# A change to a kernel

A Trainium2 kernel in Tile. Each change is traced through the code before it is run; then its result is given, and at the end why.

## The inputs

From the reference program:

~~~python
D_MODEL = 1024
BATCH = 1
SEQ = 512
DEPTH = 1
DEC_BATCH = 1
DEC_SEQ = 32
PAST_LEN = 256
CHUNK = 64
N_META = 16
D_FF = 2816
D_CONV = 1024
CONV_WIDTH = 3
N_HEADS = 16
QK_NOPE = 64
QK_ROPE = 32
QK_DIM = QK_NOPE + QK_ROPE
V_HEAD = 64
Q_LORA = 384
KV_LORA = 128
ROPE_THETA = 10000.0
RMS_EPS = 1e-6
Q_BLOCK = 128
NEG_INF = -1e30
COL_SIZES = (D_CONV, D_CONV, D_CONV, Q_LORA, KV_LORA, QK_ROPE, D_MODEL, D_MODEL)
D_IN_ALL = sum(COL_SIZES)
kernel_name = "hybrid_shortconv_mla_macaron_stream_step"
_drawn_inputs = setup_inputs
def setup_inputs(seed: int = 0) -> dict:
    key = jax.random.key(seed)
    ks = jax.random.split(key, 32)
    f32 = jnp.float32
    def nrm(k, shape, scale):
        return jax.random.normal(k, shape, f32) * scale
    def gain(k, dim):
        return 1.0 + 0.02 * jax.random.normal(k, (DEPTH, dim), f32)
    return {
        "x_prompt": nrm(ks[0], (BATCH, SEQ, D_MODEL), 1.0),
        "x_sample": nrm(ks[1], (DEC_BATCH, DEC_SEQ, D_MODEL), 1.0),
        "cache_conv": nrm(ks[2], (DEPTH, DEC_BATCH, CONV_WIDTH - 1, D_CONV), 1.0),
        "cache_kv_latent": nrm(ks[3], (DEPTH, DEC_BATCH, PAST_LEN, KV_LORA), 1.0),
        "cache_k_rope": nrm(ks[4], (DEPTH, DEC_BATCH, PAST_LEN, QK_ROPE), 1.0),
        "meta_tokens": nrm(ks[5], (N_META, D_MODEL), 1.0),
        "ffn1_norm": gain(ks[6], D_MODEL),
        "ffn1_w_gate": nrm(ks[7], (DEPTH, D_MODEL, D_FF), D_MODEL ** -0.5),
        "ffn1_w_up": nrm(ks[8], (DEPTH, D_MODEL, D_FF), D_MODEL ** -0.5),
        "ffn1_w_down": nrm(ks[9], (DEPTH, D_FF, D_MODEL), D_FF ** -0.5),
        "mix_norm": gain(ks[10], D_MODEL),
        "w_in_all": nrm(ks[11], (DEPTH, D_MODEL, D_IN_ALL), D_MODEL ** -0.5),
        "conv_w": nrm(ks[12], (DEPTH, CONV_WIDTH, D_CONV), CONV_WIDTH ** -0.5),
        "w_conv_out": nrm(ks[13], (DEPTH, D_CONV, D_MODEL), D_CONV ** -0.5),
        "q_a_norm": gain(ks[14], Q_LORA),
        "w_uq": nrm(ks[15], (DEPTH, Q_LORA, N_HEADS * QK_DIM), Q_LORA ** -0.5),
        "kv_a_norm": gain(ks[16], KV_LORA),
        "w_ukv": nrm(ks[17], (DEPTH, KV_LORA, N_HEADS * (QK_NOPE + V_HEAD)), KV_LORA ** -0.5),
        "q_norm": gain(ks[18], QK_DIM),
        "k_norm": gain(ks[19], QK_DIM),
        "w_mla_out": nrm(ks[20], (DEPTH, N_HEADS * V_HEAD, D_MODEL), (N_HEADS * V_HEAD) ** -0.5),
        "w_out_all": nrm(ks[21], (DEPTH, D_MODEL, D_MODEL), D_MODEL ** -0.5),
        "ffn2_norm": gain(ks[22], D_MODEL),
        "ffn2_w_gate": nrm(ks[23], (DEPTH, D_MODEL, D_FF), D_MODEL ** -0.5),
        "ffn2_w_up": nrm(ks[24], (DEPTH, D_MODEL, D_FF), D_MODEL ** -0.5),
        "ffn2_w_down": nrm(ks[25], (DEPTH, D_FF, D_MODEL), D_FF ** -0.5),
    }
def setup_inputs(seed=0):
    import zlib
    import numpy as np
    out = dict(_drawn_inputs(seed))
    spreads = {}
    factors = {'ffn1_norm': 4.803,
     'q_a_norm': 8.0,
     'kv_a_norm': 2.746,
     'q_norm': 8.0,
     'k_norm': 8.0,
     'ffn2_norm': 7.95,
     'cache_conv': 3.876}
    for name, (base, spread) in spreads.items():
        noise = np.random.default_rng([zlib.crc32(name.encode()), seed]).standard_normal(out[name].shape)
        drawn = base * np.exp(spread * noise) if base else spread * noise
        out[name] = __import__('jax').numpy.asarray(drawn.astype(out[name].dtype))
    for name, factor in factors.items():
        out[name] = (out[name] * factor).astype(out[name].dtype)
    return out
~~~

## The kernel

This version passes the check below. Parts that the changes do not touch are left out, as marked.

~~~python
from contextlib import ExitStack
from functools import partial
from itertools import chain
import numpy as np
import concourse.bacc as bacc
import concourse.bass as bass
import concourse.tile as tile
from concourse import mybir
from concourse._compat import with_exitstack
from concourse.bass_utils import run_bass_kernel_spmd
from concourse.masks import make_identity
F32 = mybir.dt.float32
F32R = mybir.dt.float32r
I32 = mybir.dt.int32
AF = mybir.ActivationFunctionType
ALU = mybir.AluOpType
AX = mybir.AxisListType
PSUM = bass.MemoryType.PSUM
DRAM = bass.MemoryType.DRAM
P = 128
D = 1024
KD = D // P
META, SAMP, SEQ, PAST = 16, 32, 512, 256
MS = META + SAMP
T = MS + SEQ
L = SAMP + SEQ
FF = 2816
NF = FF // P
HEADS, NOPE, ROPE, QK, VD = 16, 64, 32, 96, 64
HALF = ROPE // 2
QLORA, KVL = 384, 128
KQ = QLORA // P
EPS = 1e-6
CHUNK = 64
NOSYNC = mybir.DependencyInfo(mybir.DependencyClass.NoSync, mybir.DependencyReason.DATA)
NQ = SEQ // P
G = 4
NG = HEADS // G
OB, OC, OV = 0, D, 2 * D
OQ = 3 * D
OKV = OQ + QLORA
OGC = OKV + KVL + ROPE
OGM = OGC + D
KEYS = PAST + SAMP + META + SEQ
KP = PAST + SAMP
QP = 32
QW = QP + SAMP + SEQ
NEG = -1e30
WMAX = KD * P
OUT_ORDER = (0, 4, 1, 5, 2, 6, 3, 7)
class Pieces:
    def __init__(self, engine):
        self.engine = engine
# ... lines 54 to 57 left out
        def pieces(out, a, b):
            n = out.shape[1]
            step = max(1, 256 // int(np.prod(out.shape[2:])))
            count = -(-n // step)
            cuts = [n * j // count for j in range(count + 1)]
            for lo, hi in zip(cuts, cuts[1:]):
                last = op(out[:, lo:hi], a[:, lo:hi], b[:, lo:hi])
            return last
        return pieces
@with_exitstack
def encoder_step(ctx: ExitStack, tc: tile.TileContext, i, o):
    nc = tc.nc
    V, S, PE, GP = nc.vector, nc.scalar, nc.tensor, Pieces(nc.gpsimd)
    def dma(out, in_):
        return nc.sync.dma_start(out, in_)
    def f(ap):
        return ap.bitcast(F32)
    gp = ctx.enter_context(tc.tile_pool(name="glob", bufs=1))
    wp = ctx.enter_context(tc.tile_pool(name="wts", bufs=3))
    dp = ctx.enter_context(tc.tile_pool(name="spill", bufs=1, space=DRAM))
    ident = gp.tile([P, P], F32, tag="ident", name="ident")
    make_identity(nc, ident)
    ones = gp.tile([P, 1], F32, tag="ones", name="ones")
    GP.memset(ones, 1.0)
    cT = gp.tile([P, 72], F32, tag="cT", name="cT")
    gkv = gp.tile([P, KVL], F32, tag="gkv", name="gkv")
    cs = gp.tile([P, 5, 2, HALF], F32, tag="cs", name="cs")
    xh = gp.tile([P, KD, T], F32R, tag="xh", name="xh")
    xl = gp.tile([P, KD, T], F32R, tag="xl", name="xl")
    r1 = gp.tile([P, 5], F32, tag="r1", name="r1")
    r2 = gp.tile([P, 5], F32, tag="r2", name="r2")
    r3 = gp.tile([P, 5], F32, tag="r3", name="r3")
    gqk = gp.tile([P, 2], F32, tag="gqk", name="gqk")
    y_dram = dp.tile([KD, P, T], F32, tag="y_dram", name="y_dram")
    cy_dram = dp.tile([KD, P, L], F32, tag="cy_dram", name="cy_dram")
    gt_dram = dp.tile([2 * KD, P, L], F32, tag="gt_dram", name="gt_dram")
    cb_dram = dp.tile([KD, P, L], F32, tag="cb_dram", name="cb_dram")
    at_dram = dp.tile([KD, P, L], F32, tag="at_dram", name="at_dram")
    G1, GM, G2, GQA, CW, CC = 0, 8, 16, 24, 27, 51
    highs = []
    def split(hi, lo, src, E=None):
        a = S.copy(hi, src)
        highs.append(a)
        return a, (E or V).tensor_sub(lo, src, f(hi))
    def load(srcs, tiles=None, E=None):
        raw, hi, lo = tiles or (
            wp.tile([P, WMAX], F32, tag="wr", name="wr", bufs=2),
            wp.tile([P, WMAX], F32R, tag="wh", name="wh", bufs=3),
            wp.tile([P, WMAX], F32R, tag="wl", name="wl", bufs=3),
# ... lines 107 to 124 left out
    def load_early(ws, rows):
        tiles = [
            [wp.tile([P, WMAX], d, tag=t, name=t, bufs=b) for d, t, b in (
# ... lines 128 to 140 left out
    def mm3(out, a, b, start, stop, onto=False):
        first = PE.matmul(out, a[0], b[0], start=start, stop=False, skip_group_check=onto)
        PE.matmul(out, a[0], b[1], start=False, stop=False, skip_group_check=onto)
        PE.matmul(out, a[1], b[0], start=False, stop=stop, skip_group_check=onto)
        return first
    def at_k(ops, k, cols=slice(None)):
        return ops[0][:, k, cols], ops[1][:, k, cols]
    def rsqrt(pool, out, v, tag):
        sh = list(v.shape)
        a = pool.tile(sh, F32, tag=tag + "a", name=tag + "a")
        b = pool.tile(sh, F32, tag=tag + "b", name=tag + "b")
        V.tensor_scalar(
            out.bitcast(I32), v.bitcast(I32), -0.5, 1597463007.0, op0=ALU.mult, op1=ALU.add
        )
        for _ in range(3):
            V.tensor_mul(a, out, out)
            V.scalar_tensor_tensor(b, a, -0.5, v, op0=ALU.mult, op1=ALU.mult)
            V.scalar_tensor_tensor(out, b, 1.5, out, op0=ALU.add, op1=ALU.mult)
# ... lines 159 to 171 left out
    def halves(ap, lo=0):
        return ap[:, lo:].rearrange("p (h n) -> p h n", n=(T - lo) // 2)
    def summed(pool, gain, lo, y):
        n = (T - lo) // 2
        KH = KD // 2
        xsh = pool.tile([P, KH, 4, n], F32R, tag="xsh", name="xsh")
        xsl = pool.tile([P, KH, 4, n], F32R, tag="xsl", name="xsl")
        def gates():
            return pool.tile([P, 2, 2 * n], F32, tag="tg", name="tg", bufs=3)
        def combine(k, after=None):
# ... lines 182 to 197 left out
            if after:
                for x in made:
                    tc.add_manual_dep(x.ins, after.ins.name, NOSYNC, reason="later")
            return made[-1]
        return gates, (xsh, xsl), [partial(combine, k) for k in range(KH)]
    def ffn(pool, acc, one, wg, wu, wd, lo, y, R, w0, sums, before, done, finale=None):
        n = (T - lo) // 2
        N2 = 2 * n
        KH = KD // 2
        HW = KH * P
# ... lines 208 to 212 left out
        def pair_tiles(p):
            if p not in a:
                a[p] = [
                    pool.tile([P, 2, N2], F32R, tag=t, name=t, bufs=3) for t in ("ah", "al")
                ]
            return a[p]
        def rows():
            return pool.tile([P, N2], F32, tag="tu", name="tu", bufs=2)
        def two(ap):
            return ap.rearrange("p (h n) -> p h n", n=n)
# ... lines 223 to 258 left out
        def moving(what):
            if what < 4:
                return lambda k: (xsh[:, k, what], xsl[:, k, what])
            k0, q = ((0, 0), (KH, 0), (KH, 1))[what - 4]
            return lambda k: at_k(xs, k0 + k, cols[q])
        X1, X2, X3, X4, B11, B21, B22 = (moving(j) for j in range(7))
        def fetch(w, p):
            c0 = 2 * p * P
            raw = [
                wp.tile([P, WMAX], F32, tag="wr", name="wr", bufs=2),
                pool.tile([P, WMAX], F32, tag="wq", name="wq", bufs=2),
# ... lines 270 to 278 left out
        def operands(raw, after=None):
            def parts(*args):
                views, made = halved(*args)
                steps.extend(made)
                return views
            steps = []
            a11, a12, a21, a22 = (t[:, h * HW : (h + 1) * HW] for t in raw for h in range(2))
            sums = [pool.tile([P, 2 * HW], F32, tag="ws", name="ws", bufs=2) for _ in range(2)]
            s1, s3, s2, s4 = (t[:, h * HW : (h + 1) * HW] for t in sums for h in range(2))
            A = parts(raw[0], wp, "w", 3)
            steps.append(V.tensor_add(s1, a21, a22))
            steps.append(V.tensor_add(s3, a21, a11))
            B = parts(sums[0], pool, "y", 3)
# ... lines 292 to 295 left out
            if after:
                for j, x in enumerate(steps):
                    tc.add_manual_dep(x.ins, after[j > 1].ins.name, NOSYNC, reason="later")
            return views
        def halved(src, where, tag, bufs):
            hi, lo = (
                where.tile(list(src.shape), F32R, tag=tag + t, name=tag + t, bufs=bufs)
                for t in "hl"
            )
            made = split(hi, lo, src)
            return [
                [t[:, h * HW : (h + 1) * HW].rearrange("p (k c) -> p k c", c=P) for t in (hi, lo)]
                for h in range(src.shape[1] // HW)
            ], made
        def product(out, w, x, first=True):
            for k in range(KH):
                mm = mm3(out, at_k(w, k), x(k), first and k == 0, k == KH - 1, not first)
            return mm
        def kept(src):
            t = pool.tile([P, n], F32, tag="kept", name="kept", bufs=4)
            S.copy(t, src)
            return t
        def job(p, ops, finish, into):
# ... lines 319 to 332 left out
            u3 = pool.tile([P, n], F32, tag="kept", name="kept", bufs=4)
# ... lines 334 to 342 left out
        def plain_job(p, w, finish, into):
            out = into()
            for j in range(2):
                ops = load([w[:, (2 * p + j) * P : (2 * p + j + 1) * P]])
                ps = acc()
                for k in range(KD):
                    for q in range(2):
                        mm3(ps[:, q, :n], at_k(ops, k), at_k(xs, k, cols[q]), k == 0, k == KD - 1)
                S.copy(two(out(j)), ps[:, :, :n])
                yield
            finish()
            yield
        G = {}
        def gate_job(p, ops):
            def into():
                G[p] = gates()
                return lambda j: G[p][:, j]
            def finish():
                g = G[p]
                V.tensor_mul(g, g, R[:, None, lo:].to_broadcast([P, 2, N2]))
                S.activation(g, g, AF.Silu)
            return job(p, ops, finish, into) if ops else plain_job(p, wg, finish, into)
        def up_job(p, ops):
            u = []
            def into():
                u.extend(rows() for _ in range(2))
                return lambda j: u[j]
            def finish():
                ah, al = pair_tiles(p)
                for j in range(2):
                    V.tensor_mul(u[j], u[j], G[p][:, j])
                    split(ah[:, j], al[:, j], u[j], V if p == NF // 2 - 1 else GP)
            return job(p, ops, finish, into)
        def down(pairs, last):
# ... lines 377 to 380 left out
            def weights(m):
                ws[m // group] = load([wd[r0 : r0 + nf * P, m * P : (m + group) * P]])
            def open_(m):
                if m and m % group == 0:
                    weights(m)
                return acc()
            def part(ps, m, j0, j1, behind=None):
                w = ws[m // group]
                mc = slice((m % group) * P, (m % group + 1) * P)
                for j in range(j0, j1):
                    ah, al = a[pairs[j // 2]]
                    for q in range(2):
# ... lines 393 to 397 left out
                        if behind and j == j0:
                            tc.add_manual_dep(mm.ins, behind.ins.name, NOSYNC, reason="later")
            def close(ps, m):
                t = two(rows())
                V.scalar_tensor_tensor(t, ps[:, :, :n], 0.5, Rv, op0=ALU.mult, op1=ALU.mult)
                V.tensor_add(halves(y[:, m], lo), halves(y[:, m], lo), t)
                if last:
                    done(m)
# ... lines 406 to 459 left out
        for x, (make, w, p) in enumerate(jobs):
# ... lines 461 to 471 left out
            if x + 1 < len(jobs):
                ops = operands(raws[x + 1], combine and x == 0 and made[-2:])
                if "u3" in G:
                    tc.add_manual_dep(made_hi[0].ins, G["u3"].ins.name, NOSYNC, reason="later")
            if x + 2 < len(jobs):
                raws.append(fetch(*jobs[x + 2][1:]))
            if d:
# ... lines 479 to 481 left out
                for _ in d:
                    pass
            if make is up_job:
                ready = next((c for c in chunks if c[-1] == p), ready)
# ... lines 486 to 489 left out
        for _ in d:
            pass
    def gained(m, ysrc, gain, lo, sq, tmp):
        g = cT[:, gain + m : gain + m + 1]
        S.activation(xh[:, m, lo:], ysrc, AF.Identity, scale=g)
        made = V.scalar_tensor_tensor(
            xl[:, m, lo:], ysrc, g, f(xh[:, m, lo:]), op0=ALU.mult, op1=ALU.subtract
        )
        if m == 0:
            GP.tensor_mul(sq[:, lo:], ysrc, ysrc)
        else:
            GP.tensor_mul(tmp[:, lo:], ysrc, ysrc)
            GP.tensor_add(sq[:, lo:], sq[:, lo:], tmp[:, lo:])
        return made
    def token_rstd(pool, ps, sq, rstd, meta):
        ms = pool.tile([P, 5], F32, tag="ms", name="ms")
# ... lines 506 to 511 left out
        if meta:
            sqm = pool.tile([P, MS], F32, tag="sqm", name="sqm")
# ... lines 514 to 522 left out
    R1 = gp.tile([P, T], F32, tag="R", name="R1", bufs=2)
    R2 = gp.tile([P, T], F32, tag="R", name="R2", bufs=2)
    kvt = gp.tile([P, 5, KVL + ROPE], F32, tag="kvt", name="kvt")
    with ExitStack() as es:
        pool = es.enter_context(tc.tile_pool(name="ffn1", bufs=1, reuse_waits="tile"))
        y = pool.tile([P, KD, T], F32, tag="y", name="y")
        craw = pool.tile([P, P], F32, tag="craw", name="craw")
        qkr = pool.tile([2, QK], F32, tag="qkr", name="qkr")
        xp = pool.tile([P, 4, D], F32, tag="xsh", name="xp")
        xm = pool.tile([P, D], F32, tag="xsl", name="xm")
        ss = pool.tile([P, 5], F32, tag="ss", name="ss")
        ms1 = pool.tile([P, 5], F32, tag="ms", name="ms1")
        wg, wu, wd = (i[f"ffn1_w_{x}"][0] for x in ("gate", "up", "down"))
        psum1 = es.enter_context(tc.tile_pool(name="ps1", bufs=2, space=PSUM, reuse_waits="tile"))
        def acc():
            return psum1.tile([P, 2, 512], F32, tag="acc", name="acc")
        with tc.tile_pool(name="ps0", bufs=4, space=PSUM, reuse_waits="tile") as psum:
            def px():
                return psum.tile([P, 512], F32, tag="px", name="px")
            def rows(src, r, n):
                dma(craw[r : r + n], src)
            rows(i["ffn1_norm"].rearrange("o (k p) -> (o k) p", p=P), G1, 8)
            def first_rows(c0, c1):
                dma(xm[META:MS, c0:c1], i["x_sample"][0, :, c0:c1])
                dma(xm[:META, c0:c1], i["meta_tokens"][:, c0:c1])
                for t in range(2):
                    dma(xp[:, t, c0:c1], i["x_prompt"][0, t * P : (t + 1) * P, c0:c1])
# ... lines 550 to 577 left out
            for t, step in enumerate((3, 5, 8, 10, 6)):
                junk = pool.tile([P, D], F32, tag="tg", name="junk", bufs=3)
# ... lines 580 to 582 left out
                tc.add_manual_dep(x.ins, steps[step].ins.name, NOSYNC, reason="later")
            V.tensor_scalar(ms1, ss, 1.0 / D, EPS, op0=ALU.mult, op1=ALU.add)
            rsqrt(pool, r1, ms1, "nr")
        psum2 = es.enter_context(tc.tile_pool(name="ps1b", bufs=1, space=PSUM, reuse_waits="tile"))
        def one(tag):
            return psum2.tile([P, 512], F32, tag=tag, name=tag, bufs=2 if tag == "b" else 1)
# ... lines 589 to 611 left out
        def done(m):
            if m == 0:
                late["yms"] = pool.tile([P, KD, MS], F32, tag="zh", name="yms")
                late["sq"] = pool.tile([P, T], F32, tag="xsl", name="sq")
                late["tmp"] = pool.tile([P, T], F32, tag="tg", name="sqt", bufs=3)
                late["wkv"] = pool.tile([P, KD, KVL + ROPE], F32, tag="xsh", name="wkv")
# ... lines 618 to 623 left out
            if m == KD - 2:
                dma(wkv, i["w_in_all"][0, :, OKV:OGC].rearrange("(k p) c -> p k c", p=P))
                for k in range(KD):
                    x = V.tensor_scalar_mul(wkv[:, k], wkv[:, k], cT[:, GM + k : GM + k + 1])
                    tc.add_manual_dep(x.ins, made.ins.name, NOSYNC, reason="later")
# ... lines 629 to 648 left out
    early = es_early.enter_context(
        tc.tile_pool(name="early", bufs=1, side="right", reuse_waits="tile")
    )
    es_back = ctx.enter_context(ExitStack())
    with ExitStack() as es:
        pool = es.enter_context(tc.tile_pool(name="mix", bufs=1, reuse_waits="tile"))
        psum = es.enter_context(tc.tile_pool(name="ps2", bufs=2, space=PSUM, reuse_waits="tile"))
        def bank(tag):
            return psum.tile([P, 512], F32, tag=tag, name=tag)
        NL = L // 2
        KR = QK + 4
        MR = 96
        qh = early.tile([P, KQ, L], F32R, tag="qh", name="qh")
        ql = early.tile([P, KQ, L], F32R, tag="ql", name="ql")
        sqw = early.tile([P, 5 * G * QK], F32, tag="sqw", name="sqw")
        kvh = early.tile([P, 7 * P], F32R, tag="kvh", name="kvh")
        kvl = early.tile([P, 7 * P], F32R, tag="kvl", name="kvl")
        RR = early.tile([P, T], F32, tag="RR", name="RR")
        kpe = early.tile([P, 7, ROPE], F32, tag="kpe", name="kpe")
        sqq = early.tile([P, L], F32, tag="c1", name="sqq")
        NC = (T - META + 4) // 2
        EX = SEQ + 2 + SAMP + 2
        ext = early.tile([P, EX], F32, tag="ext", name="ext")
        cv = early.tile([P, EX - 2], F32, tag="cv", name="cv")
        rt = [early.tile([P, 5 * G * HALF], F32, tag=f"rt{j}", name="rt") for j in range(4)]
        pc = early.tile([P, 2, KVL], F32, tag="sqk", name="pc")
# ... lines 675 to 714 left out
        sk = pool.tile([P, 5], F32, tag="sk", name="sk")
        rk5 = pool.tile([P, 5], F32, tag="rk5", name="rk5")
# ... lines 717 to 725 left out
        ssr = pool.tile([P, 7], F32, tag="ssr", name="ssr")
        sqr = pool.tile([P, 7, ROPE], F32, tag="sqr", name="sqr")
# ... lines 728 to 749 left out
        kTh = pool.tile([P, KEYS], F32R, tag="kTh", name="kTh")
        kTl = pool.tile([P, KEYS], F32R, tag="kTl", name="kTl")
        qTh = pool.tile([P, QW], F32R, tag="qTh", name="qTh")
        qTl = pool.tile([P, QW], F32R, tag="qTl", name="qTl")
        NV = [META + (t + 1) * P for t in range(NQ)]
        PO = [sum(NV[:t]) for t in range(NQ)]
        pws = [pool.tile([P, sum(NV)], F32, tag=f"pw{j}", name="pw") for j in range(2)]
        NT = [512 - j * P for j in range(NQ)]
        pTh = [pool.tile([P, n], F32R, tag=f"pTh{j}", name="pTh") for j, n in enumerate(NT)]
        pTl = [pool.tile([P, n], F32R, tag=f"pTl{j}", name="pTl") for j, n in enumerate(NT)]
        pM = pool.tile([MR, 512], F32R, tag="pM", name="pM")
        NS = 2 * SAMP
        sTh = pool.tile([P, 3, NS], F32R, tag="sTh", name="sTh")
        sTl = pool.tile([P, 3, NS], F32R, tag="sTl", name="sTl")
        cm = pool.tile([P, KEYS + QW], F32, tag="K", name="cm", bufs=2)[QK:KR]
# ... lines 765 to 771 left out
        gs = pool.tile([P, 1], F32, tag="gs", name="gs")
# ... lines 773 to 775 left out
        ncv = pool.tile([P, 4, KD], F32, tag="ncv", name="ncv")
        C0 = META - 4
        st = {}
        def win(c):
            return i["w_in_all"][0, :, c : c + P]
        def w_mla(m):
            return i["w_mla_out"][0, :, m * P : (m + 1) * P]
        def conv_c(c):
            def use(q, ps, x):
                if q == 0:
                    st["c1"] = early.tile([P, 2 * NC], F32, tag="c1", name="c1")
                V.tensor_mul(st["c1"][:, q * NC : (q + 1) * NC], ps, RR[:, x])
            return win(OC + c * P), C0, NC, use
# ... lines 789 to 793 left out
                        ext[:, SEQ + 2 : SEQ + 4],
                        cT[:, CC : CC + 16].rearrange("p (j k) -> p j k", k=KD)[:, :, c],
                    )
                    V.tensor_mul(ext[:, :2], ps[:, 2:4], c1[:, 2:4])
                    V.tensor_mul(ext[:, SEQ + 4 :], ps[:, 4 : 4 + SAMP], c1[:, 4 : 4 + SAMP])
                    V.tensor_mul(ext[:, 2 : 2 + NC - 36], ps[:, 36:], c1[:, 36:NC])
                    return
                V.tensor_mul(ext[:, 2 + NC - 36 : 2 + SEQ], ps, c1[:, NC:])
                GP.tensor_copy(ncv[:, 0:2, c], ext[:, SEQ : SEQ + 2])
                GP.tensor_copy(ncv[:, 2:4, c], ext[:, EX - 2 : EX])
                taps = [cT[:, CW + 8 * j + c : CW + 8 * j + c + 1] for j in range(3)]
                S.activation(cv, ext[:, : EX - 2], AF.Identity, scale=taps[0])
                tap = c1[:, : EX - 2]
                for j in (1, 2):
                    S.activation(tap, ext[:, j : j + EX - 2], AF.Identity, scale=taps[j])
                    GP.tensor_add(cv, cv, tap)
            return win(OV + c * P), C0, NC, use
        def conv_b(c):
            def use(q, ps, x):
                if q == 0:
                    st["b1"] = pool.tile([P, L], F32, tag="b1", name="b1")
                b1 = st["b1"]
                V.tensor_mul(b1[:, q * NL : (q + 1) * NL], ps, R2[:, x])
                if q == 1:
                    GP.tensor_mul(b1[:, :SAMP], b1[:, :SAMP], cv[:, SEQ + 2 :])
                    GP.tensor_mul(b1[:, SAMP:], b1[:, SAMP:], cv[:, :SEQ])
                    dma(cy_dram[c], b1)
            return win(OB + c * P), META, NL, use
        def spilled(w, dst, scaled):
            def use(q, ps, x):
                if q == 0:
                    st["b1"] = pool.tile([P, L], F32, tag="b1", name="b1")
                b1 = st["b1"][:, q * NL : (q + 1) * NL]
                if scaled:
                    V.tensor_mul(b1, ps, R2[:, x])
                else:
                    S.copy(b1, ps)
                if q == 1:
                    dma(dst, st["b1"])
            return w, META, NL, use
        def stream():
            units = []
            for c in range(KD):
                units += [conv_c(c), conv_v(c), conv_b(c)]
            units += [spilled(win(OGC + m * P), gt_dram[m], True) for m in range(2 * KD)]
            units += [
                spilled(i["w_conv_out"][0, :, m * P : (m + 1) * P], cb_dram[m], False)
                for m in range(KD)
            ]
            block = lambda u: load([u[0]], E=GP)
            w = block(units[0])
            for n, (_, lo, wd, use) in enumerate(units):
                if n == 5 * KD:
                    for k in range(KD):
                        raw = early.tile([P, L], F32, tag=("c1", "cv", "ext")[k % 3], name="raw")
                        dma(raw, cy_dram[k])
                        split(xh[:, k, META:], xl[:, k, META:], raw)
                for q in range(2):
                    ps = bank("f")[:, :wd]
                    x = slice(lo + q * wd, lo + (q + 1) * wd)
                    for k in range(KD):
                        mm3(ps, at_k(w, k), at_k((xh, xl), k, x), k == 0, k == KD - 1)
                        if (q, k) == (0, 3) and n + 1 < len(units):
                            nxt = block(units[n + 1])
                        yield 0.345
                    use(q, ps, x)
                done_units.append(n)
                w = nxt
        def first_outs():
            for m in range(AHEAD):
                w = load([w_mla(m)[: (KD - 1) * P]], E=GP)
                if m == 0:
                    t = psum.tile([P, 2, 512], F32, tag="s", name="s", bufs=1)
                    ps = [t[:, q, :NL] for q in range(2)]
                else:
                    ps = [bank("acc" if m == 1 else "f")[:, :NL] for q in range(2)]
                outs.append(ps)
                for k in range(KD - 1):
                    for q in range(2):
                        x = slice(q * NL, (q + 1) * NL)
                        x = mm3(ps[q], at_k(w, k), at_k((vh, vl), k, x), k == 0, False)
                        if k == 0 and m:
                            behind(x, turned[NQ if m > 1 else 0])
                        yield 0.345
        def last_outs():
            for m, ps in sorted(enumerate(outs), key=lambda x: x[0] < 2):
                for q in range(2):
                    x = slice(q * NL, (q + 1) * NL)
                    mm3(ps[q], at_k(w_last, 0, slice(m * P, (m + 1) * P)), at_k((vh, vl), KD - 1, x), False, True)
                    V.tensor_mul(gates[m][:, x], ps[q], gates[m][:, x])
                V.tensor_add(gates[m], gates[m], convs[m])
        def behind(x, y):
            tc.add_manual_dep(x.ins, y.ins.name, NOSYNC, reason="later")
        AHEAD = 3
        outs = []
        done_units = []
        filler = chain(stream(), first_outs())
        debt = [0.0]
        def fill(us):
            debt[0] += us
            while debt[0] > 0:
                t = next(filler, None)
                if t is None:
                    return
                debt[0] -= t
        def expand_kv(pr, us):
            kw = load(
                [i["w_ukv"][0, :, pr * 2 * P : (pr + 1) * 2 * P]],
                [
                    pool.tile([P, 2 * P], d, tag=t, name=t)
                    for d, t in ((F32, "wkr"), (F32R, "wkh"), (F32R, "wkl"))
                ],
            )
            K = pool.tile([P, 7, 2, QK], F32, tag="K", name="K", bufs=2)
            VV = pool.tile([P, 7, 2, 2, VD], F32R, tag="VV", name="VV", bufs=2)
            Vh, Vl = VV[:, :, :, 0], VV[:, :, :, 1]
            for t in range(7):
                ps = bank("acc")[:, : 2 * P]
                c = slice(t * P, (t + 1) * P)
                mm3(ps, (kvh[:, c], kvl[:, c]), at_k(kw, 0), True, True)
                ps = ps.rearrange("p (h c) -> p h c", c=P)
                S.copy(K[:, t, :, :NOPE], ps[:, :, :NOPE])
                split(Vh[:, t], Vl[:, t], ps[:, :, NOPE:])
                fill(us)
            VM = pool.tile([MR, 2, VD], F32R, tag="VM", name="VM", bufs=2)
            for j, v in enumerate((Vh, Vh, Vl)):
                GP.tensor_copy(VM[32 * j : 32 * (j + 1)], f(v[32:64, 4]))
            sq = early.tile([P, 7, 2, NOPE], F32, tag="sqk", name="sqk")
            GP.tensor_mul(sq, K[:, :, :, :NOPE], K[:, :, :, :NOPE])
            vk = pool.tile([P, 7, 2], F32, tag="vk", name="vk")
            rk = pool.tile([P, 7, 2], F32, tag="rk", name="rk")
            V.reduce_sum(vk, sq, axis=AX.X)
            V.tensor_add(vk, vk, ssr[:, :, None].to_broadcast([P, 7, 2]))
            V.tensor_scalar(vk, vk, 1.0 / QK, EPS, op0=ALU.mult, op1=ALU.add)
            rsqrt(pool, rk, vk, "ka")
            V.tensor_mul(
                K[:, :, :, :NOPE], K[:, :, :, :NOPE],
                rk[:, :, :, None].to_broadcast([P, 7, 2, NOPE]),
            )
            V.tensor_mul(
                K[:, :, :, NOPE:], kpe[:, :, None, :].to_broadcast([P, 7, 2, ROPE]),
                rk[:, :, :, None].to_broadcast([P, 7, 2, ROPE]),
            )
            return K, VV, VM
        def expand_q(g, us):
            w = load(
                [i["w_uq"][0, :, g * G * QK : (g + 1) * G * QK]],
                [sqw]
                + [early.tile([P, KQ * G * QK], F32R, tag=t, name=t) for t in ("wqh", "wql")],
            )
            Q = pool.tile([P, 5, G, QK], F32, tag="Q", name="Q", bufs=2)
            for t in range(5):
                ps = bank("acc")[:, : G * QK]
                c = slice(SAMP + t * P, SAMP + (t + 1) * P) if t < 4 else slice(0, P)
                for k in range(KQ):
                    mm3(ps, at_k((qh, ql), k, c), at_k(w, k), k == 0, k == KQ - 1)
                S.copy(Q[:, t], ps.rearrange("p (h c) -> p h c", c=QK))
                fill(us)
            sq = sqw.rearrange("p (t h c) -> p t h c", h=G, c=QK)
            Qf = Q.rearrange("p t h c -> p (t h c)")
            GP.tensor_mul(sqw, Qf, Qf)
            vq = pool.tile([P, 5, G], F32, tag="vq", name="vq")
            rr = pool.tile([P, 5, G], F32, tag="rr", name="rr")
            V.reduce_sum(vq, sq, axis=AX.X)
            V.scalar_tensor_tensor(
                vq, vq, 1.0 / QK, rq2[:, :, None].to_broadcast([P, 5, G]),
                op0=ALU.mult, op1=ALU.mult,
            )
            V.tensor_scalar_add(vq, vq, EPS)
            rsqrt(pool, rr, vq, "qa")
            V.tensor_mul(rr, rr, rq[:, :, None].to_broadcast([P, 5, G]))
            V.tensor_mul(Q, Q, rr[:, :, :, None].to_broadcast([P, 5, G, QK]))
            rope(
                V, Q[:, :, :, NOPE : NOPE + HALF], Q[:, :, :, NOPE + HALF :],
                cs[:, :, 0, None, :].to_broadcast([P, 5, G, HALF]),
                cs[:, :, 1, None, :].to_broadcast([P, 5, G, HALF]),
                [P, 5, G, HALF],
            )
            return Q
        def turn(h, K, Q, us):
            e = h % 2
            h = h % G
            pk = bank("acc")
            for t in range(4):
                PE.transpose(pk[:QK, t * P : (t + 1) * P], K[:, t, e], ident)
            ck = slice(KP + META, KEYS)
            S.activation(kTh[:QK, ck], pk[:QK], AF.Identity, scale=gs[:QK])
            V.scalar_tensor_tensor(
                kTl[:QK, ck], pk[:QK], gs[:QK], f(kTh[:QK, ck]), op0=ALU.mult, op1=ALU.subtract
            )
            pk = bank("acc")
            for t in range(4):
                PE.transpose(pk[:QK, t * P : (t + 1) * P], Q[:, t, h], ident)
            cq = slice(QP + SAMP, QW)
            split(qTh[:QK, cq], qTl[:QK, cq], pk[:QK])
            fill(us)
            pk = bank("acc")
            for t in range(2):
                PE.transpose(pk[:QK, t * P : (t + 1) * P], K[:, 5 + t, e], ident)
            PE.transpose(pk[:QK, PAST : PAST + MS], K[:MS, 4, e], ident[:MS, :MS])
            n = PAST + MS
            PE.transpose(pk[:QK, n : n + SAMP], Q[:SAMP, 4, h], ident[:SAMP, :SAMP])
            S.activation(kTh[:QK, :n], pk[:QK, :n], AF.Identity, scale=gs[:QK])
            V.scalar_tensor_tensor(
                kTl[:QK, :n], pk[:QK, :n], gs[:QK], f(kTh[:QK, :n]),
                op0=ALU.mult, op1=ALU.subtract,
            )
            cq = slice(QP, QP + SAMP)
            split(qTh[:QK, cq], qTl[:QK, cq], pk[:QK, n : n + SAMP])
        def score(out, q0, k0, n):
            mm3(
                out,
                (qTh[:KR, q0 : q0 + P], qTl[:KR, q0 : q0 + P]),
                (kTh[:KR, k0 : k0 + n], kTl[:KR, k0 : k0 + n]),
                True,
                True,
            )
        def pv(t):
            return pws[h % 2][:, PO[t] : PO[t] + NV[t]]
        def soft(nm, sm, col, src, dst, rows=slice(0, P)):
            V.tensor_reduce(
                nm[rows, col : col + 1], src, axis=AX.XY if len(src.shape) == 3 else AX.X,
                op=ALU.max, negate=True,
            )
            return S.activation(
                dst, src, AF.Exp, bias=nm[rows, col : col + 1], accum_out=sm[rows, col : col + 1]
            )
        def sample_values(VV, at, pS):
            n = 2 * SAMP
            ps = bank("t")
            for j in range(2):
                PE.transpose(
                    ps[:, j * n : (j + 1) * n], pS[:n, j * P : (j + 1) * P], ident[:n, :n]
                )
            PE.transpose(ps[:SAMP, 2 * n : 3 * n], pS[:n, 2 * P :], ident[:n, :n])
            split(sTh[:, :2], sTl[:, :2], ps[:, : 2 * n].rearrange("p (j c) -> p j c", c=n))
            split(sTh[:SAMP, 2], sTl[:SAMP, 2], ps[:SAMP, 2 * n : 3 * n])
            fill(1.4)
            ov = bank("t")
            for j, (t, r) in enumerate(((5, P), (6, P), (4, SAMP))):
                mm3(
                    ov[:n, :P].rearrange("p (h c) -> p h c", c=VD),
                    (sTh[:r, j], sTl[:r, j]),
                    (VV[:r, t, :, 0], VV[:r, t, :, 1]),
                    j == 0,
                    j == 2,
                )
            so = pool.tile([2 * SAMP, P], F32, tag="so", name="so")
            S.copy(so, ov[:n, :P])
            ov = bank("t")
            PE.transpose(ov[:, :n], so, ident[:n, :n])
            for h in range(2):
                half = slice(h * VD, (h + 1) * VD)
                V.tensor_copy(at[half, :SAMP], ov[half, h * SAMP : (h + 1) * SAMP])
        turned = {}
        KV = {0: expand_kv(0, 0.4)}
        ps = bank("t")
        for t in range(4):
            PE.matmul(
                ps[:, t : t + 1], sqq[:, SAMP + t * P : SAMP + (t + 1) * P], ones,
                start=True, stop=True,
            )
        PE.matmul(ps[:SAMP, 4:5], sqq[:, :SAMP], ones, start=True, stop=True)
        mq = pool.tile([P, 5], F32, tag="mq", name="mq")
        rq = pool.tile([P, 5], F32, tag="rq", name="rq")
        rq2 = pool.tile([P, 5], F32, tag="rq2", name="rq2")
        V.memset(mq, 1.0)
        V.scalar_tensor_tensor(
            mq[:, :4], ps[:, :4], 1.0 / QLORA, r2[:, :4], op0=ALU.mult, op1=ALU.mult
        )
        V.scalar_tensor_tensor(
            mq[:SAMP, 4:5], ps[:SAMP, 4:5], 1.0 / QLORA, r2[:SAMP, 4:5],
            op0=ALU.mult, op1=ALU.mult,
        )
        V.tensor_mul(mq, mq, r2)
        V.tensor_scalar_add(mq, mq, EPS)
        rsqrt(pool, rq, mq, "kr")
        V.tensor_mul(rq, rq, r2)
        V.tensor_mul(rq2, rq, rq)
        Qs = {0: expand_q(0, 0.1)}
        fill(17.0)
        turn(0, KV[0][0], Qs[0], 2.6)
        fill(0.8)
        for h in range(HEADS):
            g, pr, e = h // G, h // 2, h % 2
            if e == 0:
                at = pool.tile([P, L], F32, tag="at", name="at")
                pS = pool.tile([P, KP], F32, tag="pS", name="pS")
            K, VV, VM = KV[pr]
            pw = pws[e]
            nm = pool.tile([P, 5], F32, tag="nm", name="nm", bufs=2)
            sm = pool.tile([P, 5], F32, tag="sm", name="sm", bufs=2)
            inv = pool.tile([P, 5], F32, tag="inv", name="inv", bufs=2)
            q0 = QP + SAMP
            ps = psum.tile([P, 2, 512], F32, tag="s", name="s", bufs=1)
            score(ps[:, 0, :192], q0, KP, 192)
            score(ps[:, 0, 192 : 192 + NV[1]], q0 + P, KP, NV[1])
            score(ps[:, 1, : NV[2]], q0 + 2 * P, KP, NV[2])
            soft(nm, sm, 0, ps[:, 0, : NV[0]], pv(0))
            soft(nm, sm, 1, ps[:, 0, 192 : 192 + NV[1]], pv(1))
            soft(nm, sm, 2, ps[:, 1, : NV[2]], pv(2))
            rows = slice(SAMP * e, SAMP * (e + 1))
            pss = bank("t")
            score(pss[:, :KP], QP - SAMP * e, 0, KP)
            fill(3.8)
            ps = psum.tile([P, 2, 512], F32, tag="s", name="s", bufs=1)
            n = NV[3] // 2
            for j in range(2):
                score(ps[:, j, :n], q0 + 3 * P, KP + j * n, n)
            soft(nm, sm, 3, ps[:, :, :n], pv(3).rearrange("p (j n) -> p j n", n=n))
            V.reciprocal(inv[:, :4], sm[:, :4])
            for t in range(NQ - 1, -1, -1):
                V.tensor_scalar_mul(pv(t), pv(t), inv[:, t : t + 1])
            last = soft(nm, sm, 4, pss[rows, :KP], pS[rows], rows)
            V.reciprocal(inv[rows, 4:5], sm[rows, 4:5])
            V.tensor_scalar_mul(pS[rows], pS[rows], inv[rows, 4:5])
            if h + 1 < HEADS:
                turn(h + 1, KV[(h + 1) // 2][0], Qs[(h + 1) // G], 2.6)
            if h % G == 1 and g + 1 < NG:
                Qs[g + 1] = expand_q(g + 1, 0.0)
            elif e == 0 and pr + 1 < HEADS // 2:
                KV[pr + 1] = expand_kv(pr + 1, 0.3)
            else:
                fill(2.2)
            if h == HEADS - 2:
                while len(done_units) <= 5 * KD:
                    next(filler)
                es_early.close()
                back = es_back.enter_context(
                    tc.tile_pool(name="back", bufs=1, side="right", reuse_waits="tile")
                )
                vh = back.tile([P, KD, L], F32R, tag="vh", name="vh")
                vl = back.tile([P, KD, L], F32R, tag="vl", name="vl")
                raws = [back.tile([P, L], F32, tag=f"raw{j}", name="raw") for j in range(3)]
                mixed = [back.tile([P, L], F32, tag=f"mixed{j}", name="mixed") for j in range(2 * AHEAD)]
                gates, convs = mixed[:AHEAD], mixed[AHEAD:]
                w_last = load(
                    [i["w_mla_out"][0, (KD - 1) * P :, : AHEAD * P]],
                    [
                        back.tile([P, AHEAD * P], d, tag=t, name=t)
                        for d, t in ((F32, "raw0"), (F32R, "wmh"), (F32R, "wml"))
                    ],
                )
                for k in range(KD - 1):
                    raw = raws[k % 3]
                    dma(raw, at_dram[k])
                    split(vh[:, k], vl[:, k], raw)
            if h == HEADS - 1:
                sample_values(VV, at, pS)
            for j in range(NQ):
                ps = bank("t")
                for t in range(j, NQ):
                    a = PO[t] + META + j * P
                    x = PE.transpose(ps[:, (t - j) * P : (t - j + 1) * P], pw[:, a : a + P], ident)
                turned[j] = x
                split(pTh[j], pTl[j], ps[:, : NT[j]])
                fill(0.5)
            ps = bank("t")
            for t in range(NQ):
                turned[NQ] = PE.transpose(
                    ps[:32, t * P : (t + 1) * P], pw[:, PO[t] : PO[t] + 32], ident
                )
            S.copy(pM[:32], ps[:32])
            V.tensor_sub(pM[32:64], ps[:32], f(pM[:32]))
            S.copy(pM[64:], ps[:32])
            fill(1.0)
            ov = bank("t")
            for j in range(NQ):
                vj = VV[:, j, e].rearrange("p s c -> p (s c)")
                for x in (pTh[j], pTl[j]):
                    PE.matmul(ov[:, 512 - NT[j] :], vj, x, start=j == 0 and x is pTh[j], stop=j == NQ - 1 and x is pTl[j])
            PE.matmul(ov[:VD], VM[:, e], pM, start=False, stop=True, skip_group_check=True)
            half = slice(e * VD, (e + 1) * VD)
            other = slice((1 - e) * VD, (2 - e) * VD)
            S.copy(at[half, SAMP:], ov[other])
            V.tensor_add(at[half, SAMP:], ov[half], at[half, SAMP:])
            if e:
                if pr < KD - 1:
                    sample_values(VV, at, pS)
                    dma(at_dram[pr], at)
                else:
                    last_high = split(vh[:, pr], vl[:, pr], at)[0]
            fill(0.6)
        fill(1e9)
        for m in range(AHEAD):
            sc = back.tile([P, L], F32, tag=f"raw{m}", name="sc")
            dma(sc, gt_dram[m])
            behind(S.activation(sc, sc, AF.Sigmoid), last)
            dma(convs[m], cb_dram[m])
            GP.tensor_mul(convs[m], convs[m], sc)
            dma(gates[m], gt_dram[KD + m])
            behind(S.activation(gates[m], gates[m], AF.Sigmoid), last)
        last_outs()
        ps = bank("t")
        PE.transpose(ps[: 4 * KD, :P], ncv.rearrange("p j c -> p (j c)"), ident)
        nco = pool.tile([4 * KD, P], F32, tag="nco", name="nco")
        V.tensor_copy(nco, ps[: 4 * KD, :P])
        for j in range(2):
            dma(o[2][0, 0, j].rearrange("(c p) -> c p", p=P), nco[j * KD : (j + 1) * KD])
            dma(o[5][0, 0, j].rearrange("(c p) -> c p", p=P), nco[(2 + j) * KD : (3 + j) * KD])
    with ExitStack() as es:
        es2 = es.enter_context(ExitStack())
        yp = es.enter_context(tc.tile_pool(name="y2", bufs=1, reuse_waits="tile"))
        y = yp.tile([P, KD, T], F32, tag="y", name="y")
        sq = yp.tile([P, T], F32, tag="sq", name="sq")
        psum = es2.enter_context(tc.tile_pool(name="ps3", bufs=4, space=PSUM, reuse_waits="tile"))
        late = es2.enter_context(tc.tile_pool(name="late", bufs=1, reuse_waits="tile"))
        tmp = late.tile([P, T], F32, tag="sqt", name="sqt")
        R3 = gp.tile([P, T], F32, tag="R", name="R3", bufs=2)
        NL = L // 2
        def two(ap):
            return ap.rearrange("p (h n) -> p h n", n=NL)
        def w_out(m):
            return i["w_out_all"][0, :, m * P : (m + 1) * P]
        def project(w, ops, k0=0, k1=KD, into=None):
            w, ps = into or (load([w]), psum.tile([P, 2, 512], F32, tag="acc", name="late"))
            for k in range(k0, k1):
                for q in range(2):
                    x = slice(q * NL, (q + 1) * NL)
                    mm3(ps[:, q, :NL], at_k(w, k), at_k(ops, k, x), k == 0, k == KD - 1)
            return ps[:, :, :NL] if k1 == KD else (w, ps)
        def gate(m):
            sg = late.tile([P, L], F32, tag="sg", name="sg", bufs=4)
            dma(sg, gt_dram[m])
            S.activation(sg, sg, AF.Sigmoid)
            return sg
        mh = late.tile([P, KD, L], F32R, tag="mh", name="mh")
        ml = late.tile([P, KD, L], F32R, tag="ml", name="ml")
        for m in range(AHEAD):
            split(mh[:, m], ml[:, m], gates[m])
        for m in range(AHEAD, KD):
            sc = gate(m)
            cb = late.tile([P, L], F32, tag="cb", name="cb", bufs=2)
            dma(cb, cb_dram[m])
            GP.tensor_mul(cb, cb, sc)
            sg = gate(KD + m)
            n = len(highs)
            ps = project(w_mla(m), (vh, vl))
            if m == AHEAD + 2:
                behind(highs[n], last_high)
            V.tensor_mul(two(sg), ps, two(sg))
            V.tensor_add(sg, sg, cb)
            split(mh[:, m], ml[:, m], sg)
        es_back.close()
        es_sums = es.enter_context(ExitStack())
        xpool = es_sums.enter_context(
            tc.tile_pool(name="sums", bufs=1, side="right", reuse_waits="tile")
        )
        gates, X, combine = summed(xpool, G2, META, y)
        sums = gates, X, []
        opened = []
        for j, m in enumerate(OUT_ORDER):
            if j == 0:
                opened = [project(w_out(x), (mh, ml), 0, KD - 1) for x in (0, 4)]
            if j < 2:
                ps = project(None, (mh, ml), KD - 1, KD, opened[j])
            else:
                ps = project(w_out(m), (mh, ml))
            yo = late.tile([P, L], F32, tag="yo", name="yo", bufs=2)
            dma(yo, y_dram[m, :, META:])
            V.tensor_add(halves(y[:, m], META), ps, two(yo))
            gained(m, y[:, m, META:], G2, META, sq, tmp)
            if j % 2:
                combine[j // 2]()
        es2.close()
        pool = es.enter_context(tc.tile_pool(name="ffn2", bufs=1, reuse_waits="tile"))
        psum = es.enter_context(tc.tile_pool(name="ps4", bufs=2, space=PSUM, reuse_waits="tile"))
        def acc():
            return psum.tile([P, 2, 512], F32, tag="acc", name="acc")
        def one(tag):
            return psum.tile([P, 512], F32, tag=tag, name=tag, bufs=2 if tag == "b" else 1)
        def before(step):
            if step == 0:
                token_rstd(pool, one("b"), sq, r3, False)
            else:
                return spread(one("b1"), one("b2"), r3, R3, SAMP)
        def emit(m, t0=0, t1=4):
            ps = one("b")
            n = t1 - t0
            for t in range(t0, t1):
# ... lines 1274 to 1276 left out
            if t0 == 0:
                pt = one("b1")
                PE.transpose(pt[:SAMP, :P], y[:, m, META:MS], ident)
                os = pool.tile([SAMP, P], F32, tag="kept", name="os", bufs=4)
                V.tensor_copy(os, pt[:SAMP, :P])
            ot = pool.tile([P, n, P], F32, tag="tu", name="ot", bufs=2)
# ... lines 1283 to 1286 left out
        def finale(m, q):
            emit(m, *((0, 3), (3, 4))[q])
        def done(m):
            if m > 0:
                emit(m - 1)
# ... lines 1292 to 1295 left out
_OUTS = [
# ... lines 1297 to 1315 left out
def build(inputs):
    nc = bacc.Bacc("TRN2", target_bir_lowering=False, num_devices=1, dynamic_dma_scratch_size=1024)
    arrays, ins = {}, {}
    for name, a in list(inputs.items()) + list(constants().items()):
        a = np.ascontiguousarray(a)
        arrays[f"in_{name}_dram"] = a
        ap = nc.dram_tensor(
            f"in_{name}_dram", a.shape, mybir.dt.from_np(a.dtype), kind="ExternalInput"
        ).ap()
        ins[name] = ap
    outs = [
        nc.dram_tensor(f"out_{n}_dram", s, F32, kind="ExternalOutput").ap()
        for n, s in enumerate(_OUTS)
    ]
    with tile.TileContext(nc, schedule_with_timeline_sim=True) as tc:
        encoder_step(tc, ins, outs)
    return nc, arrays
def kernel(**inputs):
    nc, arrays = build(inputs)
    r = run_bass_kernel_spmd(nc, [arrays], core_ids=[0])
    return tuple(r.results[0][f"out_{n}_dram"] for n in range(len(_OUTS)))
~~~

## The check

Each version is built for the chip and then run in the instruction-level simulator with its race detector on. The run must end, and the outputs must be finite and agree with the reference within bounds. A version can fail by a data race, a semaphore race, a deadlock, NaN or inf, wrong values, a read of memory that it has not written, or a refusal by the build. The simulator fills memory that was never written with NaN and refuses most reads of bytes that still belong to an earlier tile. Tile gives a tile its slot at its first write; tiles of one tag take their slots in the order in which the code first writes them, while other ready work may be reordered; a deadlock over slots is found when the kernel is built. The race detector takes semaphore waits and drains, with what follows from them, as order. Queue order serves between TensorE's matmuls and transposes, except in the row-tile case below; on another engine it does not order a compute instruction's write after an earlier compute instruction's read, whatever the distance. It also counts as data races, when nothing orders them, two engines on one PSUM bank and 32-partition quadrant, reads included; two matmuls from different row tiles of one tiling mode into one bank and quadrant; and two Pool instructions in which different Q7 cores both read or both write the same 16 partitions, the cores being counted from each operand's start partition. A wait on an engine's compute instruction covers its earlier compute instructions. Most reads of SBUF or PSUM bytes last written under another tensor's name are refused, padding included.

## Change 1, to the kernel above

~~~diff
--- before.py
+++ after.py
@@ -1095,7 +1095,7 @@
             rows = slice(SAMP * e, SAMP * (e + 1))
             pss = bank("t")
             score(pss[:, :KP], QP - SAMP * e, 0, KP)
-            fill(3.8)
+            fill(4.6)
             ps = psum.tile([P, 2, 512], F32, tag="s", name="s", bufs=1)
             n = NV[3] // 2
             for j in range(2):
@@ -1108,13 +1108,13 @@
             V.reciprocal(inv[rows, 4:5], sm[rows, 4:5])
             V.tensor_scalar_mul(pS[rows], pS[rows], inv[rows, 4:5])
             if h + 1 < HEADS:
-                turn(h + 1, KV[(h + 1) // 2][0], Qs[(h + 1) // G], 2.6)
+                turn(h + 1, KV[(h + 1) // 2][0], Qs[(h + 1) // G], 3.0)
             if h % G == 1 and g + 1 < NG:
-                Qs[g + 1] = expand_q(g + 1, 0.0)
+                Qs[g + 1] = expand_q(g + 1, 0.2)
             elif e == 0 and pr + 1 < HEADS // 2:
-                KV[pr + 1] = expand_kv(pr + 1, 0.3)
+                KV[pr + 1] = expand_kv(pr + 1, 0.45)
             else:
-                fill(2.2)
+                fill(3.2)
             if h == HEADS - 2:
                 while len(done_units) <= 5 * KD:
                     next(filler)
@@ -1147,7 +1147,7 @@
                     x = PE.transpose(ps[:, (t - j) * P : (t - j + 1) * P], pw[:, a : a + P], ident)
                 turned[j] = x
                 split(pTh[j], pTl[j], ps[:, : NT[j]])
-                fill(0.5)
+                fill(0.7)
             ps = bank("t")
             for t in range(NQ):
                 turned[NQ] = PE.transpose(
@@ -1156,7 +1156,7 @@
             S.copy(pM[:32], ps[:32])
             V.tensor_sub(pM[32:64], ps[:32], f(pM[:32]))
             S.copy(pM[64:], ps[:32])
-            fill(1.0)
+            fill(1.2)
             ov = bank("t")
             for j in range(NQ):
                 vj = VV[:, j, e].rearrange("p s c -> p (s c)")
@@ -1173,7 +1173,7 @@
                     dma(at_dram[pr], at)
                 else:
                     last_high = split(vh[:, pr], vl[:, pr], at)[0]
-            fill(0.6)
+            fill(0.8)
         fill(1e9)
         for m in range(AHEAD):
             sc = back.tile([P, L], F32, tag=f"raw{m}", name="sc")
~~~

### Trace

1. The hunks in order.
- `fill(3.8)` → `fill(4.6)`, between the two `psum.tile(..., tag="s", bufs=1)` tiles of a head. It moves filler work only.
- `turn(..., 2.6)` → 3.0 (one fill inside `turn`); `expand_q(g + 1, 0.0)` → 0.2 (five fills); `expand_kv(pr + 1, 0.3)` → 0.45 (seven fills); `fill(2.2)` → 3.2.
- In the `j` loop `fill(0.5)` → 0.7 (four times); `fill(1.0)` → 1.2; `fill(0.6)` → 0.8.
- No shape, index or tag changes. The position of filler instructions in code order changes. The filler touches PSUM tags "f", "s" and "acc", the early pool, `vh`/`vl`, `xh`/`xl` and the DRAM spills.

2. Filler length. `units` holds 24 conv units, 16 gate units and 8 conv-out units, 48 in all. Each yields for 2 `q` × 8 `k`, so `stream()` gives 768 yields of 0.345, or 264.96. `first_outs()` adds 3 × 7 × 2 = 42 yields. `fill` keeps a running `debt`, so the yields taken are the smallest n with 0.345·n at or above the sum requested.

3. Requests before the head loop: 7 × 0.4 = 2.8, 5 × 0.1 = 0.5, 17.0, 2.6 and 0.8. Total 23.7, unchanged.

4. Requests per head after the change.
- Even heads 0 to 12: 4.6 + 3.0 + 3.15 + 2.8 + 1.2 + 0.8 = 15.55. Seven of them give 108.85.
- Heads 1, 5, 9: 4.6 + 3.0 + 1.0 + 4.8 + 1.4 (`sample_values`) = 14.8. Three give 44.4.
- Heads 3, 7, 11, 13: 4.6 + 3.0 + 3.2 + 4.8 + 1.4 = 17.0. Four give 68.0.
- Sum with the prologue at the end of head 13: 244.95.

5. Is `first_outs` reached before `vh`, `vl` exist? At `if h == HEADS - 2` the sum is 244.95 + 4.6 + 3.0 + 3.2 = 255.75, which is 742 yields. That is below 768, so the filler is still in unit 46 and no unbound name is used. This closes.

6. Does the close of the early pool catch live users? `while len(done_units) <= 5 * KD` needs 41 finished units; with 742 yields, 46 are finished, so the loop takes nothing. Later units are `spilled` ones, whose `use` takes `b1` from `pool` and reads `R2` or only copies. The last `expand_q` is at h = 9 and the last `expand_kv` at h = 12. Nothing issued later takes a tile from `early`.

7. Does the `n == 5 * KD` block move somewhere harmful? It starts once 640 yields (220.8) are spent. The sum at the end of head 11 is 23.7 + 93.3 + 44.4 + 51.0 = 212.4, and 220.0 after `turn` in head 12, so it falls inside `expand_kv(7)`. It uses tags "c1", "cv", "ext" and rewrites `xh`/`xl`; `expand_kv` uses "sqk", `kvh`, `kvl` and `kpe`. Unit 39's `use` has run before the block, so all eight `cy_dram` writes precede it and all reads of the old `xh` columns are traced earlier. The rotation and tracked dependencies cover this.

8. Head 14 after the branch: 2.8 + 1.2 + 0.8 = 4.8, giving 260.55. Head 15 then traces the first "s" tile, its three scores and softmaxes, and `pss`, then `fill(4.6)`: 265.15. This exceeds 264.96. After yield 768 the debt is 0.19, still positive, so `next(filler, None)` is called again. `stream()` runs its last `use` and ends, and `chain` enters `first_outs()`.

9. What that 769th step traces: m = 0, `load([w_mla(0)...])`, then `t = psum.tile([P, 2, 512], F32, tag="s", name="s", bufs=1)` and `mm3(ps[0], ..., k == 0, False)`, a write into `t`. The debt becomes −0.155 and `fill` returns. Immediately after, head 15 traces `ps = psum.tile([P, 2, 512], F32, tag="s", name="s", bufs=1)` and the two `score` calls with `q0 + 3 * P`.

10. Is the margin of 0.19 real? Before the change the sum at the head-14 branch was 205.6, the `while` loop took the filler to 41 × 16 + 1 = 657 yields (226.7), and heads 14 and 15 added 3.6 + 11.0 = 14.6. That stops far short of 264.96, so `first_outs` began only in `fill(1e9)`, after the last "s" tile of head 15. Now it begins between that head's two "s" tiles. Every term comes from a printed call; no omitted line is inside a loop with a fill, so far as the printed structure of these functions shows, and rounding is far below 0.19.

11. Can the single "s" slot pass on? The tag has one buffer and first writes follow code order: first head-15 tile, `t`, second head-15 tile. `t` is released only after its last accessor. `outs.append(ps)` keeps it, and its last accessors are in `last_outs`: `mm3(..., at_k((vh, vl), KD - 1, x), False, True)` and `V.tensor_mul(gates[m][:, x], ps[q], ...)`.

12. What does that accessor need? `vh[:, 7]` comes from `split(vh[:, pr], vl[:, pr], at)` with pr = 7. `at` takes `ov`, which takes `pTh[j]`/`pTl[j]`, which are transposes of `pw` including t = 3. `pv(3)` is written by `soft(nm, sm, 3, ps[:, :, :n], ...)` from the second head-15 "s" tile. So the second tile waits for the release of `t`, and the release of `t` waits for results of the second tile. The cycle has no exit in any ordering, since a second buffer is absent and the tag order is fixed.

13. Remaining places. Tag "acc" is taken twice for m = 1 late in head 15, where no `turn` or expansion follows, and "f" for m = 2 has no later stream unit, so neither adds a cycle. `turned[0]` and `turned[NQ]` already exist from head 14, so `behind` finds a key. The matmuls reading `vh[:, 0]` follow its traced split.

14. Weighing: the slot cycle on PSUM tag "s" is certain on every schedule and is met while the kernel is built, before any simulated access. No other fault was found. The forecast is a deadlock over slots, found by the build.

Verdict before the run: it deadlocks (chance of passing: 4 in 100).

### Result

The version deadlocked.

~~~text
DeadlockException: Deadlock detected!
Tile s_11159 (needed by I-11160, InstMatmult from kernel.py::142) is waiting for a slot of tag 's' (without tag= or offset=, a tile's tag is its name) of pool 'ps2' (bufs=1); all of that tag's slots are held by s_11155.
Tile wh_11557 (needed by I-11560, InstTensorCopy from kernel.py::99) is waiting for a slot of tag 'wh' (without tag= or offset=, a tile's tag is its name) of pool 'wts' (bufs=3); all of that tag's slots are held by wh_11248, wh_11338, wh_11487.
Tile wr_11696 (needed by I-11699, InstDMACopy from kernel.py::72) is waiting for a slot of tag 'wr' (without tag= or offset=, a tile's tag is its name) of pool 'wts' (bufs=2); all of that tag's slots are held by wr_11556, wr_11626.
If the tiles on a line above must be live at the same time, raise bufs= for their tag or give some of them another tag.
  line 1334, in kernel: nc, arrays = build(inputs)
  line 1330, in build: with tile.TileContext(nc, schedule_with_timeline_sim=True) as tc:
~~~

## Trying a fix

Steps 8 to 12 found this fault: `s_11155` is the filler's `t`, and `s_11159` is head 15's second tile in the single slot of tag 's'. The `wh` and `wr` waits likely follow. A repair can keep `first_outs()` out until that second tile is written.

~~~diff
--- before.py
+++ after.py
@@ -888,5 +888,5 @@
         outs = []
         done_units = []
-        filler = chain(stream(), first_outs())
+        filler = stream()
         debt = [0.0]
         def fill(us):
@@ -1102,4 +1102,6 @@
                 score(ps[:, j, :n], q0 + 3 * P, KP + j * n, n)
             soft(nm, sm, 3, ps[:, :, :n], pv(3).rearrange("p (j n) -> p j n", n=n))
+            if h == HEADS - 1:
+                filler = chain(filler, first_outs())
             V.reciprocal(inv[:, :4], sm[:, :4])
             for t in range(NQ - 1, -1, -1):
~~~

Every fill keeps its new amount. `fill(4.6)` of head 15 ends the stream and returns; only after the last score tile can `t` be written. The requests then reach 274.55, or 28 yields of `first_outs`: m = 0 and m = 1 inside head 15, the latter after its `turned[0]`, and m = 2 in `fill(1e9)`. No later user of "s", "acc" or "f" remains. The new risk is the weight slots or a race where this work enters head 15, which looks small. Chance of passing: 88 in 100.

The patched version passed the check.

The run confirms that with `first_outs()` chained in after head 15's second score tile the build finds a slot for every tile and the check passes; the patched version was not run on a chip. The patch cures the fault and keeps every raised fill. It only moves the one `first_outs` step that stood between that head's two "s" tiles to a place after the second. Chaining just before `fill(1e9)` would also break the cycle, untested here, but would take that work out of head 15.

## Why change 1 failed

A slot passes on only after its tile's last accessor, and tiles of one tag are first written in code order. A tile held until the end must therefore come after every tile of its one-slot tag on which its own last use depends. The rule comes from the check's terms and from `bufs=1` in the code. Before the change only the amounts of the fills protected these lines: by the end of head 15 the filler had given 226.7 + 14.6 = 241.3 of its 264.96, and `fill(1e9)` drew the rest.

On a chip. The build stops while the instructions are being ordered, so no program exists and nothing reaches a chip.

On a chip. The build stops while the instructions are being ordered, so no program exists and nothing reaches a chip.

The trace in hindsight. Steps 8 to 12 decided it and hold: the 0.19 of debt, the 769th step, and the loop through `vh[:, 7]` and `pv(3)`. Recounted: 23.7 + 108.85 + 44.4 + 68.0 = 244.95, then 255.75, 260.55 and 265.15. The old schedule gives 205.6, 657 yields and 14.6 more, as in step 10. The failing run bears out step 10's thin margin, since its message names tag "s". The patched version starts m = 1 on tag "acc" in head 15 and m = 2 on tag "f" in `fill(1e9)`, and it builds, which agrees with step 13. `load` is partly left out, but the cycle does not rest on it.

To carry over. When fill amounts that drive a shared generator are raised, sum them against the generator's length, and check where its next stage first writes a long-lived tile on a tag whose slots the main loop still needs for work that the tile's last use depends on.
